# A change to a kernel

A Trainium2 kernel in Tile for eight cores. Each change is traced through the code before it is run; then its result is given, and at the end why.

## The inputs

From the reference program:

~~~python
D_MODEL = 1024
BATCH = 1
SEQ = 1024
DEPTH = 1
CHUNK = 64
MIX_WIDTH = D_MODEL
POOL_WIDTH = MIX_WIDTH // 2
POOL_WINDOWS = (2, 4, 8, 16)
POOL_GROUPS = len(POOL_WINDOWS)
POOL_GROUP_DIM = POOL_WIDTH // POOL_GROUPS
HGRN_WIDTH = MIX_WIDTH - POOL_WIDTH
HGRN_EXPAND = 128
HGRN_HEADS = HGRN_WIDTH // HGRN_EXPAND
HGRN_DK = HGRN_EXPAND
HGRN_DV = HGRN_WIDTH // HGRN_HEADS
IN_COLS = POOL_WIDTH + 4 * HGRN_WIDTH
D_FF = 2816
CONV_WIDTH = 3
LN_EPS = 1e-5
RMS_EPS = 1e-6
ALPHA = (2.0 * DEPTH) ** 0.25
BETA = (8.0 * DEPTH) ** -0.25
kernel_name = "hymba_pool_hgrn2_deepnorm_block"
_first_inputs = setup_float32
_narrow_inputs = setup_float32
~~~

The reference program's inputs, by name, type and shape, before any split over the cores:

~~~text
x: bfloat16 [1, 1024, 1024]
w_in: bfloat16 [1, 1024, 2560]
pool_w: bfloat16 [1, 4, 128, 128]
pool_scale: bfloat16 [1, 512]
hgrn_lb: bfloat16 [2, 512]
hgrn_gnorm: bfloat16 [1, 128]
w_out: bfloat16 [1, 1024, 1024]
ln1_g: bfloat16 [1, 1024]
ln1_b: bfloat16 [1, 1024]
w_up: bfloat16 [1, 1024, 5632]
conv_w: bfloat16 [1, 3, 5632]
conv_b: bfloat16 [1, 5632]
w_down: bfloat16 [1, 2816, 1024]
ln2_g: bfloat16 [1, 1024]
ln2_b: bfloat16 [1, 1024]
~~~

## The kernel

This version passes the check below. Parts that the changes do not touch are left out, as marked.

~~~python
import numpy as np
import ml_dtypes
from concourse import mybir
import concourse.bass as bass
from concourse.kernels.custom_comms.mesh import tile_mesh_allgather_device, tile_mesh_alltoall_device
A = mybir.ActivationFunctionType
O = mybir.AluOpType
BF = mybir.dt.bfloat16
F32 = mybir.dt.float32
U16 = mybir.dt.uint16
ds = bass.ds
G8 = [list(range(8))]
ALPHA = 2.0 ** 0.25
# ... lines 14 to 22 left out
    def span(lo, hi):
        return ((tau > lo) & (tau <= hi)).astype(np.float32)
    r8 = (tt // 8) * 8 + 3
    mats = [np.eye(128, dtype=np.float32), span(r8, tt) - span(tt, r8)]
    masks = [((tau // 8 == tt // 8) & (tau <= tt)).astype(np.float32)]
    for H in (8, 16, 32, 64):
        s0 = (tt // (2 * H)) * 2 * H
        r = s0 + H - 1
        mats.append(np.where(tt > r, span(r, tt), span(tt, r)))
        masks.append(((tau >= s0) & (tau <= r) & (tt > r)).astype(np.float32))
    mats.append((tau <= tt).astype(np.float32))
    mats.append((tau > tt).astype(np.float32))
    return np.concatenate(mats + masks, axis=1).astype(ml_dtypes.bfloat16)
NMAT = 8
def _core_consts():
    out = np.zeros((8, 128, 5 * 128), np.float32)
    t = np.arange(128)
    for c in range(8):
        h, j = c // 2, c % 2
        w = WINDOWS[h]
        tau, tt = t[:, None], t[None, :]
        band = ((tau <= tt) & (tau > tt - w)).astype(np.float32)
        diag = band / w - np.eye(128)
        first = band / np.minimum(tt + 1, w) - np.eye(128)
        cross = ((tau - 128) > tt - w).astype(np.float32) / w
        halo = np.zeros((128, 128), np.float32)
        halo[:16] = cross[112:]
        out[c, :, 0:128] = first if j == 0 else diag
        out[c, :, 128:256] = diag
        out[c, :, 256:384] = cross
        out[c, :, 384:512] = 0.0 if j == 0 else halo
        out[c, :, 512:640] = halo
    return out.astype(ml_dtypes.bfloat16)
def _flags():
    f = np.zeros((8, 128, 2), np.float32)
    for c in range(8):
        f[c, :, 0] = c % 2
    return f
def kernel(tc, ins, outs):
    nc = tc.nc
    V, S, G, T = nc.vector, nc.scalar, nc.gpsimd, nc.tensor
    D = nc.sync
    pid = nc.partition_id()
    h = nc.snap(pid // 2)
    j = nc.snap(pid % 2)
    x, w_in = ins["x"], ins["w_in"]
    gc_d = nc.inline_tensor(_global_consts(), name="gconst")
    cc_d = nc.inline_tensor(_core_consts(), name="cconst")
    fl_d = nc.inline_tensor(_flags(), name="fconst")
    from contextlib import ExitStack
    with ExitStack() as es:
        cp = es.enter_context(tc.sbuf_pool(name="cp", bufs=1))
        wp = es.enter_context(tc.sbuf_pool(name="wp", bufs=2))
        ps = es.enter_context(tc.psum_pool(name="ps", bufs=1))
        xin = [cp.tile([128, 2, 1024], BF, name=f"xin{w}") for w in range(2)]
        xh = [cp.tile([16, 1024], BF, name=f"xh{w}") for w in range(2)]
        gcst = cp.tile([128, (NMAT + NLEV) * 128], BF, name="gcst")
        w_f = cp.tile([128, 8, 128], BF, name="w_f")
        w_qg = cp.tile([128, 8, 256], BF, name="w_qg")
        w_ix = cp.tile([128, 8, 256], BF, name="w_ix")
        lbB = cp.tile([128, 2, 128], BF, name="lbB")
        prm = cp.tile([10, 128], BF, name="prm")
        flg = cp.tile([128, 2], F32, name="flg")
        ccst = cp.tile([128, 5 * 128], BF, name="ccst")
        pw = cp.tile([128, 128], BF, name="pw")
        cw = cp.tile([8, 352], BF, name="cw")
        w_out = cp.tile([128, 8, 512], BF, name="w_outt")
        xres = cp.tile([128, 2, 512], BF, name="xres")
        w_up = cp.tile([128, 2, 8, 352], BF, name="w_upt")
        rowB = cp.tile([128, 4, 512], BF, name="rowB")
        w_dn = cp.tile([128, 8, 3, 512], BF, name="w_dnt")
        wiv = w_in[0].rearrange("(k p) n -> p k n", p=128)
        def load_win(dst, base):
            D.dma_start(out=dst, in_=wiv[:, :, ds(h * 128 + base, 128)])
        def load_x(w):
            for b in range(2):
                D.dma_start(out=xin[w][:, b], in_=x[0, ds(j * 256 + 512 * w + 128 * b, 128), :])
        warm = cp.tile([1, 8], F32, name="warm")
        V.memset(warm[:], 0.0)
        S.preload_act_table_set("natural_log_exp_and_others")
# ... lines 103 to 124 stand in the diff
        def bulk_load(out, in_, lag=2):
            i_ = D.dma_start(out=out, in_=in_)
            if len(bulk) >= lag:
                tc.add_manual_dep(i_.ins, bulk[-lag].ins.name, mybir.DependencyInfo(mybir.DependencyClass.Sync, mybir.DependencyReason.DATA), reason="pace bulk loads")
            bulk.append(i_)
        wov = ins["w_out"][0].rearrange("(k p) n -> p k n", p=128)
        for k in range(0, 8, 2):
            bulk_load(w_out[:, k:k + 2], wov[:, k:k + 2, ds(j * 512, 512)])
        for w in range(2):
            for jj in range(2):
                D.dma_start(out=xres[64 * jj:64 * jj + 64, w, :], in_=x[0, ds(h * 64 + 512 * w + 256 * jj, 64), ds(j * 512, 512)])
        wuv = ins["w_up"][0].rearrange("(k p) n -> p k n", p=128)
        for k in range(0, 8, 2):
            for part in range(2):
                bulk_load(w_up[:, part, k:k + 2], wuv[:, k:k + 2, ds(pid * 352 + 2816 * part, 352)])
        for part in range(2):
            D.dma_start(out=cw[4 * part:4 * part + 3, :], in_=ins["conv_w"][0, :, ds(pid * 352 + 2816 * part, 352)])
            D.dma_start(out=cw[4 * part + 3:4 * part + 4, :], in_=ins["conv_b"][:, ds(pid * 352 + 2816 * part, 352)])
        for k, nm in enumerate(("ln1_g", "ln1_b")):
            bulk_load(rowB[:, k, :], ins[nm][:, ds(j * 512, 512)].to_broadcast([128, 512]))
        wdv = ins["w_down"][0].rearrange("(r f) n -> f r n", f=352)
        def late_loads(after):
            bulk.append(after)
            bulk.append(after)
            for r in range(0, 8, 2):
                for m in range(3):
                    n = 128 if m < 2 else 96
                    bulk_load(w_dn[:n, r:r + 2, m, :], wdv[128 * m:128 * m + n, r:r + 2, ds(j * 512, 512)])
            for k, nm in enumerate(("ln2_g", "ln2_b")):
                bulk_load(rowB[:, 2 + k, :], ins[nm][:, ds(j * 512, 512)].to_broadcast([128, 512]))
        def mat(k, n=1):
            return gcst[:, k * 128:(k + n) * 128]
        ident = mat(0)
        ones_t = cp.tile([128, 128], BF, name="ones_t")
        V.memset(ones_t[:], 1.0)
        ones_m = ones_t[:]
# ... lines 161 to 168 stand in the diff
            pw_ = ps.tile([128, 512], F32, name="pwarm", tag="u", bufs=3)
            for _ in range(n):
                T.matmul(pw_[:].rearrange("p (a b) -> p a b", a=4), lhsT=ones_m, rhs=ones_m.unsqueeze(1).to_broadcast([128, 4, 128]), start=True, stop=True)
        def bc2(ap):
            return ap.unsqueeze(1).to_broadcast([128, 2, 128])
        lr_ = cp.tile([128, 4, 128], F32, name="lrow")
        lbr = cp.tile([128, 2, 128], F32, name="lbr")
# ... lines 176 to 183 stand in the diff
            V.tensor_scalar(out=lw_[:, 0], in0=lr_[:, 0], scalar1=-1.0, scalar2=40.0, op0=O.mult, op1=O.min)
            S.activation(out=lr_[:, 2], in_=lr_[:, 1], func=A.Exp)
            S.activation(out=lw_[:, 1], in_=lw_[:, 0], func=A.Exp)
            S.activation(out=lr_[:, 3], in_=lr_[:, 2], func=A.Ln, bias=1.0)
# ... lines 188 to 197 stand in the diff
            V.tensor_copy(out=prmT[:, lo:hi], in_=pp[:, lo:hi])
        cwT = cp.tile([128, 24], F32, name="cwT")
        def conv_params():
            pp = ps.tile([128, 24], BF, name="ppc", tag="m", bufs=1)
            for m in range(3):
                n = 128 if m < 2 else 96
                T.transpose(pp[0:n, 8 * m:8 * m + 8], cw[:, 128 * m:128 * m + n], ident[0:8, 0:8])
            V.tensor_copy(out=cwT[:, 0:16], in_=pp[:, 0:16])
            V.tensor_copy(out=cwT[0:96, 16:24], in_=pp[0:96, 16:24])
        def cvp(m, part, k):
            n = 128 if m < 2 else 96
            return cwT[0:n, 8 * m + 4 * part + k:8 * m + 4 * part + k + 1]
        st_state = {}
        def stage1(w, res):
            xT = wp.tile([128, 8, 272], BF, name="xT")
            for b in range(2):
                pt = ps.tile([128, 8, 128], BF, name="pt", tag="s1", bufs=4)
                for k in range(8):
                    T.transpose(pt[:, k, :], xin[w][:, b, 128 * k:128 * k + 128], ident)
                V.tensor_copy(out=xT[:, 0:4, 16 + 128 * b:144 + 128 * b], in_=pt[:, 0:4])
# ... lines 218 to 292 stand in the diff
                pes.append(pe)
                if bank < 3:
                    for b in range(2):
                        T.matmul(pe[:, :, b, :], lhsT=lh[:, b], rhs=mat(2 * bank, 2).rearrange("p (l t) -> p l t", l=2), start=True, stop=True)
                else:
                    for b in range(2):
                        T.matmul(pe[:, 0, b, :], lhsT=lh[:, b], rhs=mat(6), start=True, stop=True)
# ... lines 300 to 321 stand in the diff
            V.tensor_tensor(out=x8k[:], in0=kT[:], in1=E[:, 0, 256:512], op=O.mult)
            lev = [(x8k, x8q)]
            for li, H in enumerate((8, 16, 32, 64)):
                X = wp.tile([128, 256], BF, name=f"X{H}", bufs=1)
                Ev = E[:, 1 + li // 2, 256 * (li % 2):256 * (li % 2) + 256].rearrange("p (n s i) -> p n s i", s=2, i=H)
                Xv = X[:].rearrange("p (n s i) -> p n s i", s=2, i=H)
                V.tensor_tensor(out=Xv[:, :, 0], in0=kT[:].rearrange("p (n s i) -> p n s i", s=2, i=H)[:, :, 0], in1=Ev[:, :, 0], op=O.mult)
                V.tensor_tensor(out=Xv[:, :, 1], in0=q2[:].rearrange("p (n s i) -> p n s i", s=2, i=H)[:, :, 1], in1=Ev[:, :, 1], op=O.mult)
                lev.append((X, X))
            qP = wp.tile([128, 256], BF, name="qP", bufs=1)
            V.tensor_tensor(out=qP[:], in0=q2[:], in1=E[:, 3, 0:256], op=O.mult)
            kS = wp.tile([128, 128], BF, name="kS", bufs=1)
# ... lines 334 to 340 stand in the diff
            for l in range(NLEV):
                a_, b_ = lev[l]
                for b in range(2):
                    T.matmul(pls[l // 2][:, l % 2, b], lhsT=a_[:, 128 * b:128 * b + 128], rhs=b_[:, 128 * b:128 * b + 128], start=True, stop=True)
            p2 = pls[2][:, 1, 0]
            T.matmul(p2, lhsT=kS[:], rhs=qP[:, 128:256], start=True, stop=True)
            for l in range(NLEV):
# ... lines 348 to 354 stand in the diff
            for k in range(8):
                T.matmul(pg[:], lhsT=w_qg[:, k, 128:256], rhs=xT[:, k, 16:272], start=k == 0, stop=k == 7)
            gc_ = wp.tile([128, 256], F32, name="gc_", bufs=1)
            V.tensor_scalar(out=gc_[:], in0=pg[:], scalar1=-40.0, scalar2=None, op0=O.max)
            S.activation(out=gc_[:], in_=gc_[:], func=A.Exp, scale=-1.0)
            S.activation(out=gc_[:], in_=gc_[:], func=A.Ln, bias=1.0)
# ... lines 361 to 371 stand in the diff
                    T.matmul(pxp[:, b], lhsT=xT[:, k, 16 + 128 * b:144 + 128 * b], rhs=w_ix[:, k, 128:256], start=k == 0, stop=k == 7)
            pxh = ps.tile([16, 128], F32, name="pxh", tag="s1", bufs=4)
            for k in range(8):
                T.matmul(pxh[:], lhsT=xT[:, k, 0:16], rhs=w_ix[:, k, 128:256], start=k == 0, stop=k == 7)
            xp = wp.tile([128, 2, 128], BF, name="xp", bufs=1)
# ... lines 377 to 383 stand in the diff
            T.matmul(pd[:, 1], lhsT=xp[:, 1], rhs=ccst[:, 128:256], start=True, stop=False)
# ... lines 385 to 398 stand in the diff
            sin = wp.tile([128, 128], BF, name="sin")
            dd = wp.tile([128, 1], F32, name="dd")
            if w == 0:
                V.tensor_scalar(out=sin[:], in0=s0, scalar1=flg[:, 0:1], scalar2=None, op0=O.mult)
            else:
                ss = st_state["S"]
                V.scalar_tensor_tensor(out=dd[:], in0=sv2[:, 0, 128:129], scalar=-1.0, in1=sv2[:, 0, 129:130], op0=O.add, op1=O.add)
# ... lines 406 to 411 stand in the diff
            T.matmul(po[:, 128:256], lhsT=v[:, 1], rhs=P[:, 1], start=True, stop=False)
            T.matmul(po[:, 128:256], lhsT=v[:, 0], rhs=P2[:], start=False, stop=False)
# ... lines 414 to 428 stand in the diff
            res["y", w] = yrv
            if w == 0:
                V.tensor_tensor(out=dd[:], in0=sv2[:, 1, 128:129], in1=sv2[:, 1, 129:130], op=O.add)
# ... lines 432 to 441 stand in the diff
            tile_mesh_allgather_device(tc, sr[:], sv[:], "R p f -> S p R f", replica_groups=G8, stream="n")
            yield
            pr = wp.tile([128, 2, 2], F32, name=f"pr{nm}")
            V.tensor_copy(out=pr[:], in_=sr[:, ds(2 * h, 2), :])
            q = wp.tile([128, 8], F32, name=f"nq{nm}")
            V.tensor_tensor(out=q[:, 0:2], in0=pr[:, 0], in1=pr[:, 1], op=O.add)
            V.tensor_tensor(out=q[:, 2:3], in0=pr[:, 0, 0:1], in1=pr[:, 1, 0:1], op=O.subtract)
            V.tensor_tensor(out=q[:, 3:4], in0=q[:, 2:3], in1=q[:, 2:3], op=O.mult)
            V.scalar_tensor_tensor(out=q[:, 4:5], in0=q[:, 3:4], scalar=0.5, in1=q[:, 1:2], op0=O.mult, op1=O.add)
            V.tensor_scalar(out=q[:, 5:6], in0=q[:, 0:1], scalar1=0.5, scalar2=None, op0=O.mult)
            S.activation(out=q[:, 6:7], in_=q[:, 4:5], func=A.Ln, scale=0.5, bias=eps[:, 1:2])
            S.activation(out=q[:, 7:8], in_=q[:, 6:7], func=A.Exp, scale=-0.5)
            zn = wp.tile([128, 512], BF, name=f"zn{nm}")
            V.tensor_scalar(out=zn[:], in0=z[:], scalar1=q[:, 5:6], scalar2=q[:, 7:8], op0=O.subtract, op1=O.mult)
# ... lines 456 to 469 stand in the diff
            for k in range(4):
                T.transpose(pz[:, k], zn[:, 128 * k:128 * k + 128], ident)
            for k in range(4):
                if k % 2 == 0:
                    V.tensor_scalar(out=hs[:, k], in0=pz[:, k], scalar1=prmT[:, 2 + k:3 + k], scalar2=prmT[:, 6 + k:7 + k], op0=O.mult, op1=O.add)
                else:
                    S.activation(out=hs[:, k], in_=pz[:, k], func=A.Identity, scale=prmT[:, 2 + k:3 + k], bias=prmT[:, 6 + k:7 + k])
            hT = wp.tile([128, 8, 4, 128], BF, name="hT", tag="big8")
            tile_mesh_allgather_device(tc, hT[:].rearrange("p r k t -> p r (k t)"), hs[:].rearrange("p k t -> p (k t)"), "R p f -> S p R f", replica_groups=G8, stream="h")
            hr = wp.tile([128, 512], BF, name="hr", bufs=1)
            G.tensor_tensor(out=hr[:], in0=zn[:], in1=rowB[:, 0], op=O.mult)
            hr2 = wp.tile([128, 512], F32, name="hr2")
            G.tensor_tensor(out=hr2[:], in0=hr[:], in1=rowB[:, 1], op=O.add)
            res["h", w] = hT
            res["r", w] = hr2
            yield
        tails = {}
# ... lines 487 to 496 stand in the diff
                    pu = ps.tile([128, 512], F32, name="pu", tag="u", bufs=3)
                    for kt in range(8):
                        c_, k = kt // 4, kt % 4
# ... lines 500 to 505 stand in the diff
                    else:
                        G.tensor_copy(out=u[:n, 0:2], in_=tails[m, part][:n, :])
                    S.copy(out=u[:n, 2:514], in_=pu[:n, :])
                    if w == 0:
                        tl = cp.tile([128, 2], BF, name=f"tl{m}{part}")
                        G.tensor_copy(out=tl[:n, :], in_=u[:n, 512:514])
                        tails[m, part] = tl
# ... lines 513 to 552 stand in the diff
            ob = wp.tile([128, 512], BF, name="ob")
            V.tensor_tensor(out=ob[:], in0=o1[:], in1=rowB[:, 3], op=O.add)
            oall = wp.tile([128, 8, 512], BF, name="oall", tag="big8")
            tile_mesh_allgather_device(tc, oall[:], ob[:], "R p f -> S p R f", replica_groups=G8, stream="o")
            for jj in range(2):
                dst = outs[0][0, 512 * w + 256 * jj:512 * w + 256 * jj + 256, :].rearrange("(b i) (c n) -> i b c n", b=4, c=2)
                D.dma_start(out=dst, in_=oall[64 * jj:64 * jj + 64].rearrange("p (b c) n -> p b c n", c=2))
            yield
        res = {}
        gens = {}
        stages = {1: stage1, 2: stage2, 3: stage3, 4: stage4}
        def adv(st, w, n=1):
            if (st, w) not in gens:
                gens[st, w] = stages[st](w, res)
            if isinstance(n, str):
                while next(gens[st, w]) != n:
                    pass
            else:
                for _ in range(n):
# ... lines 572 to 603 stand in the diff
~~~

## The check

Each version is built for the chip and then run in the instruction-level simulator with its race detector on. The run must end, and the outputs must be finite and agree with the reference within bounds. A version can fail by a data race, a semaphore race, a deadlock, NaN or inf, wrong values, a read of memory that it has not written, or a refusal by the build. The simulator fills memory that was never written with NaN and refuses most reads of bytes that still belong to an earlier tile. Tile gives a tile its slot at its first write; tiles of one tag take their slots in the order in which the code first writes them, while other ready work may be reordered; a deadlock over slots is found when the kernel is built.

## Change 1, to the kernel above

~~~diff
--- before.py
+++ after.py
@@ -103,22 +103,22 @@
         S.activation(out=warm[:, 0:2], in_=warm[:, 2:4], func=A.Exp)
         D.dma_start(out=gcst[:, 0:128], in_=gc_d[:, 0:128])
         load_x(0)
+        D.dma_start(out=xh[0][:], in_=x[0, ds(j * 240, 16), :])
         S.dma_start(out=lbB[:], in_=ins["hgrn_lb"][:, ds(h * 128, 128)].unsqueeze(0).to_broadcast([128, 2, 128]))
         load_win(w_f[:], 1024)
         load_win(w_ix[:, :, 0:128], 1536)
         load_win(w_qg[:, :, 0:128], 512)
         D.dma_start(out=gcst[:, 128:1024], in_=gc_d[:, 128:1024])
+        load_x(1)
+        D.dma_start(out=xh[1][:], in_=x[0, ds(j * 256 + 496, 16), :])
         load_win(w_qg[:, :, 128:256], 2048)
         D.dma_start(out=gcst[:, 1024:], in_=gc_d[:, 1024:])
         load_win(w_ix[:, :, 128:256], 0)
-        D.dma_start(out=xh[0][:], in_=x[0, ds(j * 240, 16), :])
         D.dma_start(out=prm[0:1, :], in_=ins["hgrn_gnorm"][:, :])
         D.dma_start(out=prm[1:2, :], in_=ins["pool_scale"][:, ds(h * 128, 128)])
         D.dma_start(out=flg[:], in_=fl_d[ds(pid, 1), :, :].rearrange("o p f -> (o p) f"))
         D.dma_start(out=ccst[:], in_=cc_d[ds(pid, 1), :, :].rearrange("o p f -> (o p) f"))
         D.dma_start(out=pw[:], in_=ins["pool_w"][0, ds(h, 1), :, :].rearrange("o p f -> (o p) f"))
-        load_x(1)
-        D.dma_start(out=xh[1][:], in_=x[0, ds(j * 256 + 496, 16), :])
         D.dma_start(out=prm[2:6, :], in_=ins["ln1_g"][0, ds(j * 512, 512)].rearrange("(k p) -> k p", p=128))
         D.dma_start(out=prm[6:10, :], in_=ins["ln1_b"][0, ds(j * 512, 512)].rearrange("(k p) -> k p", p=128))
         bulk = []
@@ -161,8 +161,6 @@
         def mask(l):
             return gcst[:, (NMAT + l) * 128:(NMAT + l + 1) * 128].bitcast(U16).unsqueeze(1).to_broadcast([128, 2, 128])
         eps = cp.tile([128, 3], F32, name="eps")
-        one_f = cp.tile([1, 1], F32, name="one_f")
-        V.memset(one_f[:], 1.0)
         V.memset(eps[:, 0:1], 1e-6)
         V.memset(eps[:, 1:2], 1e-5)
         def dense(n):
@@ -176,8 +174,6 @@
         lw_ = cp.tile([128, 3, 128], F32, name="lw_")
         lbRow, omlRow = lbr[:, 0], lbr[:, 1]
         prmT = cp.tile([128, 12], F32, name="prmT")
-        lq = cp.tile([128, 1], F32, name="lq")
-        l1mlb = lq[:, 0:1]
         def lb_rows():
             V.tensor_tensor(out=lr_[:, 0], in0=lbB[:, 1], in1=lbB[:, 0], op=O.subtract)
             V.tensor_scalar(out=lr_[:, 1], in0=lr_[:, 0], scalar1=40.0, scalar2=None, op0=O.min)
@@ -188,10 +184,6 @@
             S.activation(out=lw_[:, 2], in_=lw_[:, 1], func=A.Ln, bias=1.0)
             S.activation(out=lbr[:, 0], in_=lr_[:, 3], func=A.Exp, scale=-1.0)
             S.activation(out=lbr[:, 1], in_=lw_[:, 2], func=A.Exp, scale=-1.0)
-        def lb_col():
-            pc = ps.tile([128, 1], F32, name="pc", tag="m", bufs=1)
-            T.matmul(pc[:], lhsT=lw_[0:1, 2, :], rhs=one_f[0:1, :], start=True, stop=True)
-            V.tensor_scalar(out=lq[:], in0=pc[:], scalar1=-1.0, scalar2=None, op0=O.mult)
         def params(lo, hi):
             pp = ps.tile([128, 16], BF, name="pp", tag="m", bufs=1)
             T.transpose(pp[:, 0:hi], prm[0:hi, :], ident[0:hi, 0:hi])
@@ -218,75 +210,56 @@
                 S.copy(out=xT[:, 4:8, 16 + 128 * b:144 + 128 * b], in_=pt[:, 4:8])
                 if w == 0 and b == 0:
                     lb_rows()
+            pth = ps.tile([128, 8, 16], BF, name="pth", tag="s1", bufs=4)
+            for k in range(8):
+                T.transpose(pth[:, k, :], xh[w][:, 128 * k:128 * k + 128], ident[0:16, 0:16])
+            V.tensor_copy(out=xT[:, :, 0:16], in_=pth[:])
             yield "xT"
             pf = ps.tile([128, 2, 128], F32, name="pf", tag="s1", bufs=4)
             for b in range(2):
                 for k in range(8):
                     T.matmul(pf[:, b], lhsT=xT[:, k, 16 + 128 * b:144 + 128 * b], rhs=w_f[:, k], start=k == 0, stop=k == 7)
-            pfT = ps.tile([128, 256], F32, name="pfT", tag="s1", bufs=4)
+            pi = ps.tile([128, 2, 128], F32, name="pi", tag="s1", bufs=4)
+            for b in range(2):
+                for k in range(8):
+                    T.matmul(pi[:, b], lhsT=xT[:, k, 16 + 128 * b:144 + 128 * b], rhs=w_ix[:, k, 0:128], start=k == 0, stop=k == 7)
+            pq = ps.tile([128, 256], F32, name="pq", tag="s1", bufs=4)
             for k in range(8):
-                T.matmul(pfT[:], lhsT=w_f[:, k], rhs=xT[:, k, 16:272], start=k == 0, stop=k == 7)
+                T.matmul(pq[:], lhsT=w_qg[:, k, 0:128], rhs=xT[:, k, 16:272], start=k == 0, stop=k == 7)
             fc = wp.tile([128, 2, 128], F32, name="fc", bufs=1)
             V.tensor_scalar(out=fc[:], in0=pf[:], scalar1=-40.0, scalar2=None, op0=O.max)
             e1 = wp.tile([128, 2, 128], F32, name="e1", bufs=1)
             S.activation(out=e1[:], in_=fc[:], func=A.Exp, scale=-1.0)
             L1 = wp.tile([128, 2, 128], F32, name="L1", bufs=1)
             S.activation(out=L1[:], in_=e1[:], func=A.Ln, bias=1.0)
-            fcT = wp.tile([128, 256], F32, name="fcT", bufs=1)
-            V.tensor_scalar(out=fcT[:], in0=pfT[:], scalar1=-40.0, scalar2=None, op0=O.max)
             le = wp.tile([128, 2, 128], F32, name="le", bufs=1)
             V.tensor_tensor(out=le[:], in0=e1[:], in1=bc2(lbRow), op=O.mult)
-            eT = wp.tile([128, 256], F32, name="eT", bufs=1)
-            S.activation(out=eT[:], in_=fcT[:], func=A.Exp, scale=-1.0)
             L2 = le
             S.activation(out=L2[:], in_=le[:], func=A.Ln, bias=1.0)
-            LT = eT
-            S.activation(out=LT[:], in_=eT[:], func=A.Ln, bias=1.0)
             sn = wp.tile([128, 2, 128], F32, name="sn", bufs=1)
-            G.tensor_tensor(out=sn[:], in0=fc[:], in1=L1[:], op=O.add)
+            V.tensor_tensor(out=sn[:], in0=fc[:], in1=L1[:], op=O.add)
+            kx = sn
+            S.activation(out=kx[:], in_=sn[:], func=A.Exp, scale=-1.0)
             lh = wp.tile([128, 2, 128], BF, name="lh", bufs=1)
             V.tensor_tensor(out=lh[:], in0=L2[:], in1=L1[:], op=O.subtract)
+            kn = wp.tile([128, 2, 128], BF, name="kn", bufs=1)
+            V.tensor_tensor(out=kn[:], in0=kx[:], in1=bc2(omlRow), op=O.mult)
+            v = wp.tile([128, 2, 128], BF, name="v", bufs=1)
+            S.copy(out=v[:], in_=pi[:])
             yield "f"
-            pi = ps.tile([128, 256], F32, name="pi", tag="u", bufs=3)
-            for b in range(2):
-                for k in range(8):
-                    T.matmul(pi[:, 128 * b:128 * b + 128], lhsT=xT[:, k, 16 + 128 * b:144 + 128 * b], rhs=w_ix[:, k, 0:128], start=k == 0, stop=k == 7)
-            if w == 0:
-                lb_col()
-            pq = ps.tile([128, 256], F32, name="pq", tag="u", bufs=3)
-            for k in range(8):
-                T.matmul(pq[:], lhsT=w_qg[:, k, 0:128], rhs=xT[:, k, 16:272], start=k == 0, stop=k == 7)
-            v = wp.tile([128, 2, 128], BF, name="v", bufs=1)
-            S.copy(out=v[:].rearrange("p b t -> p (b t)"), in_=pi[:])
-            sT = wp.tile([128, 256], F32, name="sT", bufs=1)
-            V.tensor_tensor(out=sT[:], in0=fcT[:], in1=LT[:], op=O.add)
-            kT = wp.tile([128, 256], BF, name="kT", bufs=1)
-            S.activation(out=kT[:], in_=sT[:], func=A.Exp, scale=-1.0, bias=l1mlb)
-            yield "i"
-            pn = ps.tile([128, 258], F32, name="pn", tag="s1", bufs=4)
-            pn2 = pn[:, 0:256].rearrange("p (b t) -> p b t", b=2)
+            pn = ps.tile([128, 258], F32, name="pn", tag="u", bufs=3)
             T.matmul(pn[:, 0:128], lhsT=mat(7), rhs=lh[:, 0], start=True, stop=False)
             T.matmul(pn[:, 0:128], lhsT=ones_m, rhs=lh[:, 1], start=False, stop=True)
             T.matmul(pn[:, 128:256], lhsT=mat(7), rhs=lh[:, 1], start=True, stop=True)
             T.matmul(pn[:, 256:257], lhsT=lh[:, 0], rhs=ones_t[:, 0:1], start=True, stop=False)
             T.matmul(pn[:, 256:257], lhsT=lh[:, 1], rhs=ones_t[:, 0:1], start=False, stop=True)
             E = wp.tile([128, 4, 512], BF, name="E", bufs=1)
-            pe0 = ps.tile([128, 2, 128], F32, name="pe0", tag="s1", bufs=4)
+            pe0 = ps.tile([128, 2, 128], F32, name="pe0", tag="u", bufs=3)
             for b in range(2):
                 T.matmul(pe0[:, b, :], lhsT=lh[:, b], rhs=mat(1), start=True, stop=True)
-            dn = wp.tile([128, 2, 128], F32, name="dn", bufs=1)
-            V.tensor_tensor(out=dn[:], in0=pn2, in1=sn[:], op=O.subtract)
-            en = dn
-            S.activation(out=en[:], in_=dn[:], func=A.Exp)
-            snd = wp.tile([128, 130], BF, name="snd")
-            dt_ = wp.tile([128, 1], F32, name="dt_")
-            S.activation(out=dt_[:], in_=pn[:, 256:257], func=A.Exp)
-            qc = wp.tile([128, 256], F32, name="qc", bufs=1)
-            V.tensor_scalar(out=qc[:], in0=pq[:], scalar1=-40.0, scalar2=None, op0=O.max)
-            kh = wp.tile([128, 2, 128], BF, name="kh", bufs=1)
-            V.tensor_tensor(out=kh[:], in0=en[:], in1=bc2(omlRow), op=O.mult)
-            S.activation(out=E[:, 0, 0:256], in_=pe0[:].rearrange("p b t -> p (b t)"), func=A.Exp)
-            S.activation(out=E[:, 0, 256:512], in_=pe0[:].rearrange("p b t -> p (b t)"), func=A.Exp, scale=-1.0)
+            pkT = ps.tile([128, 2, 128], BF, name="pkT", tag="m", bufs=1)
+            for b in range(2):
+                T.transpose(pkT[:, b], kn[:, b], ident)
             pes = []
             for bank in range(1, 4):
                 pe = ps.tile([128, 2, 2, 128], F32, name="pe", tag="s1", bufs=4)
@@ -300,22 +273,35 @@
                     T.matmul(pe[:, 1, 0, :], lhsT=lh[:, 0], rhs=mat(7), start=True, stop=True)
                     T.matmul(pe[:, 1, 1, :], lhsT=lh[:, 1], rhs=mat(6), start=True, stop=False)
                     T.matmul(pe[:, 1, 1, :], lhsT=lh[:, 0], rhs=ones_m, start=False, stop=True)
+            en = wp.tile([128, 256], F32, name="en", bufs=1)
+            S.activation(out=en[:], in_=pn[:, 0:256], func=A.Exp)
+            dt_ = wp.tile([128, 1], F32, name="dt_")
+            S.activation(out=dt_[:], in_=pn[:, 256:257], func=A.Exp)
+            qc = wp.tile([128, 256], F32, name="qc", bufs=1)
+            V.tensor_scalar(out=qc[:], in0=pq[:], scalar1=-40.0, scalar2=None, op0=O.max)
+            kh = wp.tile([128, 2, 128], BF, name="kh", bufs=1)
+            V.tensor_tensor(out=kh[:], in0=en[:].rearrange("p (b t) -> p b t", b=2), in1=kn[:], op=O.mult)
+            S.activation(out=E[:, 0, 0:256], in_=pe0[:].rearrange("p b t -> p (b t)"), func=A.Exp)
+            S.activation(out=E[:, 0, 256:512], in_=pe0[:].rearrange("p b t -> p (b t)"), func=A.Exp, scale=-1.0)
+            S.activation(out=qc[:], in_=qc[:], func=A.Exp, scale=-1.0)
+            S.activation(out=qc[:], in_=qc[:], func=A.Ln, bias=1.0)
+            S.activation(out=qc[:], in_=qc[:], func=A.Exp, scale=-1.0)
+            kT = wp.tile([128, 256], BF, name="kT", bufs=1)
+            V.tensor_copy(out=kT[:], in_=pkT[:].rearrange("p b t -> p (b t)"))
+            snd = wp.tile([128, 130], BF, name="snd")
             V.tensor_copy(out=snd[:, 128:129], in_=dt_[:])
             V.tensor_tensor(out=snd[:, 129:130], in0=dt_[:], in1=snd[:, 128:129], op=O.subtract)
-            pS = ps.tile([128, 128], F32, name="pS", tag="s1", bufs=4)
+            yield "s1"
+            pS = ps.tile([128, 128], F32, name="pS", tag="u", bufs=3)
             for b in range(2):
                 T.matmul(pS[:], lhsT=kh[:, b], rhs=v[:, b], start=b == 0, stop=b == 1)
             V.tensor_copy(out=snd[:, 0:128], in_=pS[:])
             srv = wp.tile([128, 8, 130], BF, name="srv")
             tile_mesh_allgather_device(tc, srv[:], snd[:], "R p f -> S p R f", replica_groups=G8, stream="st")
-            S.activation(out=qc[:], in_=qc[:], func=A.Exp, scale=-1.0)
-            S.activation(out=qc[:], in_=qc[:], func=A.Ln, bias=1.0)
-            S.activation(out=qc[:], in_=qc[:], func=A.Exp, scale=-1.0)
             q2 = wp.tile([128, 256], BF, name="q2", bufs=1)
             V.tensor_tensor(out=q2[:], in0=pq[:], in1=qc[:], op=O.mult)
             for bank in range(1, 4):
                 S.activation(out=E[:, bank], in_=pes[bank - 1][:].rearrange("p l b t -> p (l b t)"), func=A.Exp)
-            yield "st"
             x8q = wp.tile([128, 256], BF, name="x8q", bufs=1)
             V.tensor_tensor(out=x8q[:], in0=q2[:], in1=E[:, 0, 0:256], op=O.mult)
             x8k = wp.tile([128, 256], BF, name="x8k", bufs=1)
@@ -334,7 +320,7 @@
             V.tensor_tensor(out=kS[:], in0=kT[:, 0:128], in1=E[:, 3, 256:384], op=O.mult)
             qt = wp.tile([128, 128], BF, name="qt", bufs=1)
             V.tensor_tensor(out=qt[:], in0=q2[:, 128:256], in1=E[:, 3, 384:512], op=O.mult)
-            yield "X"
+            yield "s2"
             P = wp.tile([128, 2, 128], BF, name="P")
             G.memset(P[:], 0.0)
             pls = [ps.tile([128, 2, 2, 128], F32, name="pl", tag="s1", bufs=4) for _ in range(3)]
@@ -348,7 +334,7 @@
                 V.copy_predicated(out=P[:], mask=mask(l), data=pls[l // 2][:, l % 2])
             P2 = wp.tile([128, 128], BF, name="P2", bufs=1)
             S.copy(out=P2[:], in_=p2)
-            yield "sc"
+            yield "s3"
             if w == 0:
                 params(0, 2)
             pg = ps.tile([128, 256], F32, name="pg", tag="s1", bufs=4)
@@ -361,11 +347,6 @@
             S.activation(out=gc_[:], in_=gc_[:], func=A.Exp, scale=-1.0)
             gate = wp.tile([128, 256], BF, name="gate")
             V.scalar_tensor_tensor(out=gate[:], in0=pg[:], scalar=prmT[:, 0:1], in1=gc_[:], op0=O.mult, op1=O.mult)
-            yield "g"
-            pth = ps.tile([128, 8, 16], BF, name="pth", tag="s1", bufs=4)
-            for k in range(8):
-                T.transpose(pth[:, k, :], xh[w][:, 128 * k:128 * k + 128], ident[0:16, 0:16])
-            V.tensor_copy(out=xT[:, :, 0:16], in_=pth[:])
             pxp = ps.tile([128, 2, 128], F32, name="pxp", tag="s1", bufs=4)
             for b in range(2):
                 for k in range(8):
@@ -377,7 +358,7 @@
             S.copy(out=xp[:], in_=pxp[:])
             xph = wp.tile([16, 128], BF, name="xph")
             S.copy(out=xph[:], in_=pxh[:])
-            yield "xp"
+            yield "s4"
             pd = ps.tile([128, 2, 128], F32, name="pd", tag="s1", bufs=4)
             T.matmul(pd[:, 0], lhsT=xp[:, 0], rhs=ccst[:, 0:128] if w == 0 else ccst[:, 128:256], start=True, stop=False)
             T.matmul(pd[:, 0], lhsT=xph[:], rhs=ccst[0:16, 384:512] if w == 0 else ccst[0:16, 512:640], start=False, stop=True)
@@ -385,14 +366,13 @@
             T.matmul(pd[:, 1], lhsT=xp[:, 0], rhs=ccst[:, 256:384], start=False, stop=True)
             dT = wp.tile([128, 2, 128], BF, name="dT", bufs=1)
             S.copy(out=dT[:], in_=pd[:])
-            yield "pd"
+            yield "s6"
             py = ps.tile([128, 256], F32, name="py", tag="s1", bufs=4)
             T.matmul(py[:], lhsT=pw[:], rhs=dT[:].rearrange("p b t -> p (b t)"), start=True, stop=True)
             ysend = wp.tile([128, 8, 2, 64], BF, name="ysend")
             def dup(ap):
                 return ap.rearrange("p (b i) -> p b i", b=4).unsqueeze(2).to_broadcast([128, 4, 2, 64])
             S.activation(out=ysend[:, :, 0, :].rearrange("p (b c) i -> p b c i", c=2), in_=dup(py[:]), func=A.Copy, scale=prmT[:, 1:2])
-            yield "py"
             sv2 = wp.tile([128, 2, 130], BF, name="sv2")
             V.tensor_copy(out=sv2[:], in_=srv[:, ds(2 * h, 2), :])
             s0, s1 = sv2[:, 0, 0:128], sv2[:, 1, 0:128]
@@ -406,6 +386,7 @@
                 t1 = wp.tile([128, 128], F32, name="t1s", bufs=1)
                 V.scalar_tensor_tensor(out=t1[:], in0=ss[:], scalar=dd[:], in1=s0, op0=O.mult, op1=O.add)
                 V.scalar_tensor_tensor(out=sin[:], in0=t1[:], scalar=flg[:, 0:1], in1=ss[:], op0=O.mult, op1=O.add)
+            yield "s7"
             po = ps.tile([128, 256], F32, name="po", tag="s1", bufs=4)
             T.matmul(po[:, 0:128], lhsT=v[:, 0], rhs=P[:, 0], start=True, stop=False)
             T.matmul(po[:, 0:128], lhsT=sin[:], rhs=qP[:, 0:128], start=False, stop=True)
@@ -414,15 +395,15 @@
             T.matmul(po[:, 128:256], lhsT=sin[:], rhs=qt[:], start=False, stop=True)
             o2 = wp.tile([128, 256], BF, name="o2", bufs=1)
             S.activation(out=o2[:], in_=po[:], func=A.Square)
+            t2 = wp.tile([128, 256], BF, name="t2", bufs=1)
+            V.tensor_tensor(out=t2[:], in0=po[:], in1=gate[:], op=O.mult)
+            yield "s8"
             pm = ps.tile([128, 256], F32, name="pm", tag="s1", bufs=4)
             T.matmul(pm[:], lhsT=ones_m, rhs=o2[:], start=True, stop=True)
-            yield "po"
             lr = wp.tile([128, 256], F32, name="lr", bufs=1)
             S.activation(out=lr[:], in_=pm[:], func=A.Ln, scale=1.0 / 128, bias=eps[:, 0:1])
             rs = wp.tile([128, 256], F32, name="rs", bufs=1)
             S.activation(out=rs[:], in_=lr[:], func=A.Exp, scale=-0.5)
-            t2 = wp.tile([128, 256], BF, name="t2", bufs=1)
-            V.tensor_tensor(out=t2[:], in0=po[:], in1=gate[:], op=O.mult)
             V.tensor_tensor(out=ysend[:, :, 1, :].rearrange("p (b c) i -> p b c i", c=2), in0=dup(t2[:]), in1=dup(rs[:]), op=O.mult)
             yrv = wp.tile([128, 2, 8, 64], BF, name="yrv")
             tile_mesh_alltoall_device(tc, yrv[:], ysend[:], "R p S a i -> S p a R i", replica_groups=G8, stream="y")
@@ -432,10 +413,17 @@
                 ss = wp.tile([128, 128], F32, name="ss")
                 V.scalar_tensor_tensor(out=ss[:], in0=s0, scalar=dd[:], in1=s1, op0=O.mult, op1=O.add)
                 st_state["S"] = ss
-            yield "y"
-        def norm(z, nm, res):
-            bs = wp.tile([128, 6], F32, name=f"bs{nm}")
-            V.bn_stats(out=bs[:], in_=z[:])
+            yield "s9"
+        def halves(w, nm, res, lhs, rhs, resid, z, tags):
+            bs = wp.tile([128, 2, 6], F32, name=f"bs{nm}")
+            for c_ in range(2):
+                pz_ = ps.tile([128, 256], F32, name=f"pz{nm}", tag=tags[c_], bufs={"m": 1, "s1": 4, "u": 3}[tags[c_]])
+                for i_, (l_, r_) in enumerate(zip(lhs, rhs)):
+                    T.matmul(pz_[:], lhsT=l_, rhs=r_[:, 256 * c_:256 * c_ + 256], start=i_ == 0, stop=i_ == len(lhs) - 1)
+                V.scalar_tensor_tensor(out=z[:, 256 * c_:256 * c_ + 256], in0=resid[:, 256 * c_:256 * c_ + 256], scalar=ALPHA, in1=pz_[:], op0=O.mult, op1=O.add)
+                V.bn_stats(out=bs[:, c_], in_=z[:, 256 * c_:256 * c_ + 256])
+            return bs
+        def norm(z, bs, nm, res):
             sv = wp.tile([128, 2], F32, name=f"sv{nm}")
             V.bn_aggr(out=sv[:], in_=bs[:])
             sr = wp.tile([128, 8, 2], F32, name=f"sr{nm}")
@@ -456,14 +444,10 @@
             res[0] = zn
         def stage2(w, res):
             yrv = res["y", w]
-            px = ps.tile([128, 512], F32, name="px", tag="m", bufs=1)
-            for a in range(2):
-                for hh in range(4):
-                    T.matmul(px[:], lhsT=yrv[:, a, 2 * hh:2 * hh + 2, :].rearrange("p r i -> p (r i)"), rhs=w_out[:, 4 * a + hh, :], start=a + hh == 0, stop=a * 4 + hh == 7)
             z = wp.tile([128, 512], F32, name="z", bufs=1)
-            V.scalar_tensor_tensor(out=z[:], in0=xres[:, w, :], scalar=ALPHA, in1=px[:], op0=O.mult, op1=O.add)
+            bs = halves(w, "1", res, [yrv[:, a, 2 * hh:2 * hh + 2, :].rearrange("p r i -> p (r i)") for a in range(2) for hh in range(4)], [w_out[:, i, :] for i in range(8)], xres[:, w, :], z, ("m", "s1"))
             r_ = {}
-            yield from norm(z, "1", r_)
+            yield from norm(z, bs, "1", r_)
             zn = r_[0]
             hs = wp.tile([128, 4, 128], BF, name="hs")
             pz = ps.tile([128, 4, 128], BF, name="pz", tag="m", bufs=1)
@@ -487,10 +471,7 @@
         mark = []
         def stage3(w, res):
             hT = res["h", w]
-            asend = wp.tile([128, 8, 3, 128], BF, name="asend", bufs=1)
-            if True:
-                G.memset(asend[96:128, :, 2, :], 0.0)
-            accs = {}
+            accs = res["acc", w] = {}
             for m in range(3):
                 n = 128 if m < 2 else 96
                 for part in range(2):
@@ -500,6 +481,7 @@
                         rhs = hT[:, :, k, :].rearrange("p (b c) (j i) -> p c j b i", c=2, j=2)[:, c_]
                         mm = T.matmul(pu[:n, :], lhsT=w_up[:, part, kt, 128 * m:128 * m + n], rhs=rhs, start=kt == 0, stop=kt == 7)
                     mark.append(mm)
+                    yield "mm"
                     u = wp.tile([128, 514], BF, name="u", bufs=3)
                     if w == 0:
                         G.memset(u[:n, 0:2], 0.0)
@@ -513,40 +495,38 @@
                     m2 = wp.tile([128, 512], BF, name="m2")
                     S.activation(out=m2[:n, :], in_=pu[:n, :], func=A.Identity, scale=cvp(m, part, 2), bias=cvp(m, part, 3))
                     m0 = wp.tile([128, 512], BF, name="m0")
-                    (G if part == 1 else V).tensor_scalar(out=m0[:n, :], in0=u[:n, 0:512], scalar1=cvp(m, part, 0), scalar2=None, op0=O.mult)
+                    V.tensor_scalar(out=m0[:n, :], in0=u[:n, 0:512], scalar1=cvp(m, part, 0), scalar2=None, op0=O.mult)
                     m1 = wp.tile([128, 512], BF, name="m1")
                     V.tensor_scalar(out=m1[:n, :], in0=u[:n, 1:513], scalar1=cvp(m, part, 1), scalar2=None, op0=O.mult)
                     s_ = wp.tile([128, 512], BF, name="s_")
-                    V.tensor_tensor(out=s_[:n, :], in0=m2[:n, :], in1=m1[:n, :], op=O.add)
+                    V.tensor_tensor(out=s_[:n, :], in0=m0[:n, :], in1=m1[:n, :], op=O.add)
                     ac = wp.tile([128, 512], BF, name=f"ac{part}", bufs=3)
-                    V.tensor_tensor(out=ac[:n, :], in0=s_[:n, :], in1=m0[:n, :], op=O.add)
+                    V.tensor_tensor(out=ac[:n, :], in0=s_[:n, :], in1=m2[:n, :], op=O.add)
                     accs[m, part] = ac
-                    yield
-            for m in range(3):
-                n = 128 if m < 2 else 96
-                ga = wp.tile([128, 512], BF, name="ga")
-                S.activation(out=ga[:n, :], in_=accs[m, 0][:n, :], func=A.Gelu_apprx_tanh)
-                for jj in range(2):
-                    o_ = asend[:n, :, m, 64 * jj:64 * jj + 64].rearrange("p (b c) i -> p b c i", c=2)
-                    def dp(t_):
-                        return t_[:n, 256 * jj:256 * jj + 256].rearrange("p (b i) -> p b i", b=4).unsqueeze(2).to_broadcast([n, 4, 2, 64])
-                    V.tensor_tensor(out=o_, in0=dp(ga), in1=dp(accs[m, 1]), op=O.mult)
-                yield
-            arv = wp.tile([128, 8, 3, 128], BF, name="arv")
-            tile_mesh_alltoall_device(tc, arv[:].rearrange("p r m t -> p r (m t)"), asend[:].rearrange("p r m t -> p r (m t)"), replica_groups=G8, stream="a")
-            res["a", w] = arv
-            yield
+                    yield "ev"
+        def gate_(w, m):
+            accs = res["acc", w]
+            n = 128 if m < 2 else 96
+            ga = wp.tile([128, 512], BF, name="ga")
+            S.activation(out=ga[:n, :], in_=accs[m, 0][:n, :], func=A.Gelu_apprx_tanh)
+            asend = wp.tile([128, 8, 128], BF, name=f"asend{m}", bufs=1)
+            if m == 2:
+                G.memset(asend[96:128], 0.0)
+            for jj in range(2):
+                o_ = asend[:n, :, 64 * jj:64 * jj + 64].rearrange("p (b c) i -> p b c i", c=2)
+                def dp(t_):
+                    return t_[:n, 256 * jj:256 * jj + 256].rearrange("p (b i) -> p b i", b=4).unsqueeze(2).to_broadcast([n, 4, 2, 64])
+                V.tensor_tensor(out=o_, in0=dp(ga), in1=dp(accs[m, 1]), op=O.mult)
+            arv = wp.tile([128, 8, 128], BF, name=f"arv{m}")
+            tile_mesh_alltoall_device(tc, arv[:], asend[:], replica_groups=G8, stream=f"a{m}")
+            res["a", w, m] = arv
         def stage4(w, res):
-            arv, hr2 = res["a", w], res["r", w]
-            pz2 = ps.tile([128, 512], F32, name="pz2", tag="m", bufs=1)
-            for R in range(8):
-                for m in range(3):
-                    n = 128 if m < 2 else 96
-                    T.matmul(pz2[:], lhsT=arv[:n, R, m, :], rhs=w_dn[:n, R, m, :], start=R + m == 0, stop=R == 7 and m == 2)
+            hr2 = res["r", w]
             z2 = wp.tile([128, 512], F32, name="z2", bufs=1)
-            V.scalar_tensor_tensor(out=z2[:], in0=hr2[:], scalar=ALPHA, in1=pz2[:], op0=O.mult, op1=O.add)
+            sel = [(m, R, 128 if m < 2 else 96) for m in range(3) for R in range(8)]
+            bs = halves(w, "2", res, [res["a", w, m][:n, R, :] for m, R, n in sel], [w_dn[:n, R, m, :] for m, R, n in sel], hr2, z2, ("m", "u"))
             r_ = {}
-            yield from norm(z2, "2", r_)
+            yield from norm(z2, bs, "2", r_)
             zn2 = r_[0]
             o1 = wp.tile([128, 512], BF, name="o1", bufs=1)
             V.tensor_tensor(out=o1[:], in0=zn2[:], in1=rowB[:, 2], op=O.mult)
@@ -572,32 +552,43 @@
                     next(gens[st, w], None)
         E_ = mybir.EngineType
         with tc.manual_schedule(engines={E_.PE, E_.Activation, E_.DVE}):
+            def U(w, n, what):
+                for _ in range(n):
+                    adv(3, w, what)
             dense(10)
-            adv(1, 0, "sc")
+            adv(1, 0, "s2")
             adv(1, 1, "xT")
-            adv(1, 0, "y")
-            adv(1, 1, "i")
+            adv(1, 0, "s4")
+            adv(1, 1, "f")
+            adv(1, 0, "s8")
+            adv(1, 1, "s1")
+            adv(1, 0, "s9")
+            adv(1, 1, "s3")
             adv(2, 0, 1)
-            adv(1, 1, "st")
             params(2, 10)
+            adv(1, 1, "s6")
             adv(2, 0, 9)
-            adv(1, 1, "sc")
+            adv(1, 1, "s9")
             conv_params()
-            adv(3, 0, 1)
+            dense(8)
+            adv(3, 0, "mm")
             late_loads(mark[0])
-            adv(1, 1, "py")
-            adv(3, 0, 1)
-            adv(1, 1, "po")
-            adv(3, 0, 1)
-            adv(1, 1, "y")
-            adv(3, 0, 1)
+            adv(3, 0, "mm")
             adv(2, 1, 1)
-            adv(3, 0, 1)
+            adv(3, 0, "mm")
+            adv(3, 0, "ev")
             adv(2, 1, 9)
-            adv(3, 0, 9)
-            adv(3, 1, 9)
-            adv(4, 0, 1)
-            adv(3, 1, 9)
+            adv(3, 0, "mm")
+            gate_(0, 0)
+            adv(3, 0, "mm")
+            adv(3, 0, "mm")
+            gate_(0, 1)
+            adv(3, 0, "ev")
+            gate_(0, 2)
+            for m in range(3):
+                adv(3, 1, "ev")
+                adv(3, 1, "ev")
+                gate_(1, m)
             S.preload_act_table_set("natural_log_exp_and_others")
             adv(4, 0, 9)
             adv(4, 1, 9)
~~~

### Trace

1. The hunks, in order.
- Loads: `xh[0]`, `load_x(1)` and `xh[1]` move earlier on the SP queue, with the same destinations and offsets.
- `one_f`, `lq`, `l1mlb` and `lb_col` are removed.
- Stage 1 front: `pth` moves ahead of `yield "xT"`. `pfT`, `fcT`, `eT` and `sT` go. `pi` and `pq` move from tag `u` to tag `s1`, and the copy into `v` now stands before `yield "f"`.
- `pn`, `pe0` and `pS` move to tag `u`. `pkT` is new in tag `m`. `kT` now comes from transposes of the new `kn`.
- Yield names other than "xT" and "f" become s1 to s4 and s6 to s9. `yield "s8"` stands ahead of `pm`.
- `halves` splits the output products into two 256-column tiles. `norm` takes `bs` as an argument.
- Stage 3 yields "mm" and "ev". `gate_` sends three exchanges, through `asend{m}` and `arv{m}`.
- The schedule at the end is rewritten, under `tc.manual_schedule(engines={E_.PE, E_.Activation, E_.DVE})`.

2. Removed names: does any read of `lq` or `one_f` survive? The only printed readers were `lb_col` and `kT[...] bias=l1mlb`, and both are gone. `lw_[:, 2]` is still read by the `lbr[:, 1]` activation. This closes.

3. New key path: are the operands legal and written first? `kx = sn` is rewritten in place by Exp. `kn` = exp(-sn) times `omlRow`, and `lb_rows()` has been called by then, at w 0, b 0. `pkT` is BF, as `kn` and `ident` are, and holds 2 x 128 x 2 = 512 bytes per partition, inside one 2 KiB bank. Its run lengths are even, so the paired two-byte writes that the Trainium skill describes in its PSUM page land at their own addresses. `kh` = exp(pn) times `kn` matches the old exp(pn - sn) times `omlRow`. This closes.

4. PSUM totals: tags `s1` (4), `u` (3) and `m` (1) make 8 banks. `pn` is 258 x 4 = 1032 bytes and `pe` is 2048 bytes, so each fits a bank. The total closes, but the time for which each slot is held has still to be traced along the new schedule.

5. First trips: `adv(1, 0, "s2")`. The `s1` first writes are pt, pt, pth, pf, pi, pq, pe, pe, pe. The evacuations of pt, pth, pf (into `fc`) and pi (into `v`) all come before the first `pe`. pq and three pe then hold the four slots. The `q2` multiply and the three `E[:, bank]` activations free them before "s2". No cycle here.

6. `adv(1, 1, "xT")` writes pt, pt and pth for window 1 and evacuates each at once. `xT` takes the pool default of two buffers, so window 0 keeps its own. Then `adv(1, 0, "s4")` goes through pls (three slots), P2, pg, pxp and pxh. It stops at `yield "s4"`, before `pd`. This closes.

7. `adv(1, 1, "f")` comes next. It contains:
`v = wp.tile([128, 2, 128], BF, name="v", bufs=1)` and `S.copy(out=v[:], in_=pi[:])`.
Is the single slot free? Window 0's `v` was read by pS(0), already issued. It is read again by `T.matmul(po[:, 0:128], lhsT=v[:, 0], rhs=P[:, 0], ...)` and by the two matmuls into `po[:, 128:256]`. All of these stand after `yield "s7"`. Window 0 has stopped at "s4", and those matmuls are issued only by the following call, `adv(1, 0, "s8")`.

8. Can window 1's copy wait while po(0) goes ahead? ScalarE, VectorE and TensorE are in the manual schedule, so each takes its instructions in the order of the calls. On ScalarE the order is: copy into v(1), then the window 0 work of `adv(1, 0, "s8")`, which starts with `S.copy(out=dT[:], in_=pd[:])`. On TensorE the order is pd(0), py(0), po(0). The cycle is then:
- v(1)'s copy waits for the release of v(0), whose last reader is po(0).
- po(0) stands behind py(0) on TensorE.
- py(0) has `rhs=dT[...]` and waits for the dT copy.
- The dT copy stands behind v(1)'s copy on ScalarE.
Nothing in this ring can start. The SBUF slot cannot be given to v(1).

9. Did the earlier version have this ring? There the `v` copy stood after `yield "f"`, inside "i", and `adv(1, 1, "i")` followed `adv(1, 0, "y")`, which had already issued po(0). So the fault comes from moving `v` ahead of "f" together with calling "f" for window 1 before "s8" of window 0.

10. Is there a second one, if `v` had a further slot? After `adv(1, 0, "s8")`, pd, py and po are evacuated (dT, ysend, then o2 and t2). pq(1) still holds an `s1` slot. `adv(1, 1, "s1")` writes pe three times, so pq(1) plus three pe fill all four slots. Their last readers, `q2` and the `E[:, bank]` activations, stand after `yield "s1"`. Then `adv(1, 0, "s9")` writes `pm`, with tag `s1` and bufs 4. On ScalarE `lr` reads pm and precedes the E activations. On VectorE the `ysend` product needs `rs`, which needs `lr`, and precedes `q2`. So pm waits for a slot whose release stands behind pm's own consumers. This is a second, independent ring.

11. Remaining schedule, stage 3. The mm/ev order for window 0 is mm1; ev1, mm2; ev2, mm3; ev3; mm4; gate 0; ev4, mm5; ev5, mm6; gate 1; ev6; gate 2. Each gate finds both of its parts in `accs`. `ac{part}` has three buffers, and window 1's first one reuses a tile that gate_(0, 0) has consumed. This closes.

12. `gate_` data: for m = 2 the memset covers partitions 96 to 127 and the products cover 0 to 95, so the whole of `asend2` is written before it is sent. Stage 4 reads `[:n]`. `sel` and both lists share one order, so each `arv` slice meets its `w_dn` row block. `bs` holds two groups of six, one per half, before `bn_aggr`. This closes.

13. Weighing. The ring over the one slot of `v` is met first and does not depend on timing: it follows from `bufs=1` and the fixed order on ScalarE and TensorE. The ring over the `s1` banks at `pm` comes second. The forecast is a deadlock over slots, found when the kernel is built. The remaining doubt is whether the manual schedule could let ScalarE pass over the waiting copy.

Verdict before the run: it deadlocks (chance of passing: 7 in 100).

### Result

The version deadlocked.

~~~text
concourse.bass_interp.DeadlockException: Deadlock detected!
Tile u_1080 (needed by I-1081, InstMemset from kernel.py::487) is waiting for a slot of tag 'u' (without tag= or offset=, a tile's tag is its name) of pool 'wp' (bufs=3); all of that tag's slots are held by u_1010, u_929, u_986.
Tile asend2_1328 (needed by I-1329, InstMemset from kernel.py::514) is waiting for a slot of tag 'asend2' (without tag= or offset=, a tile's tag is its name) of pool 'wp' (bufs=1); all of that tag's slots are held by asend2_1158.
Tile v_581 (needed by I-582, InstTensorCopy from kernel.py::248) is waiting for a slot of tag 'v' (without tag= or offset=, a tile's tag is its name) of pool 'wp' (bufs=1); all of that tag's slots are held by v_333.
If the tiles on a line above must be live at the same time, raise bufs= for their tag or give some of them another tag.
Core 0, ins I-589, InstTensorCopy from kernel.py::368 deadlocked waiting for instruction I-582, InstTensorCopy from kernel.py::248 to start in instruction I-589
Core 0, ins I-591, InstMatmult from kernel.py::371 deadlocked waiting for instruction I-589, InstTensorCopy from kernel.py::368 to complete in instruction I-591
Core 0, ins I-593, InstActivation from kernel.py::375 deadlocked waiting for instruction I-591, InstMatmult from kernel.py::371 to complete in instruction I-593
Core 0, ins I-593, InstActivation from kernel.py::375 deadlocked waiting for instruction I-589, InstTensorCopy from kernel.py::368 to start in instruction I-593
Core 0, ins I-600, InstMatmult from kernel.py::391 deadlocked waiting for instruction I-591, InstMatmult from kernel.py::371 to start in instruction I-600
Core 0, ins I-601, InstMatmult from kernel.py::392 deadlocked waiting for instruction I-591, InstMatmult from kernel.py::371 to start in instruction I-601
Core 0, ins I-601, InstMatmult from kernel.py::392 deadlocked waiting for instruction I-600, InstMatmult from kernel.py::391 to start in instruction I-601
[cut]
~~~

## Trying a fix

Steps 7 and 8 hold: v_581 waits for v_333, held for po at kernel.py::391 and 392; I-582 blocks the dT copy I-589, which blocks py, I-591. `v` needs two buffers. Step 10's ring also holds, so `pm` needs a bank outside `s1`. The message is cut.

~~~diff
--- before.py
+++ after.py
@@ -245,5 +245,5 @@
             kn = wp.tile([128, 2, 128], BF, name="kn", bufs=1)
             V.tensor_tensor(out=kn[:], in0=kx[:], in1=bc2(omlRow), op=O.mult)
-            v = wp.tile([128, 2, 128], BF, name="v", bufs=1)
+            v = wp.tile([128, 2, 128], BF, name="v", bufs=2)
             S.copy(out=v[:], in_=pi[:])
             yield "f"
@@ -399,5 +399,5 @@
             V.tensor_tensor(out=t2[:], in0=po[:], in1=gate[:], op=O.mult)
             yield "s8"
-            pm = ps.tile([128, 256], F32, name="pm", tag="s1", bufs=4)
+            pm = ps.tile([128, 256], F32, name="pm", tag="u", bufs=3)
             T.matmul(pm[:], lhsT=ones_m, rhs=o2[:], start=True, stop=True)
             lr = wp.tile([128, 256], F32, name="lr", bufs=1)
~~~

Two buffers cover both windows of `v`, for 512 more bytes per partition, less than the removed `fcT`, `eT` and `sT` gave back. `pm` takes a `u` bank: `pn` and `pe0` of window 1 are read before its yield "s1", so those banks are free. PSUM stays at eight banks. The waits on `u` and `asend2` look like followers of the stopped queues. The remaining risk is a later fault in the three new exchanges or in `bn_aggr` over two groups. Chance of passing: 84 in 100.

The patched version passed the check.

The run confirms that the two patched lines together let the build order everything and the outputs agree; the patched version was not run on a chip. The patch cures the fault and keeps the whole change, for 512 bytes per partition and `pm` sharing the `u` banks. The try says "held for po at kernel.py::391 and 392", but 392 reads `sin` and `qP`, not `v`. No run tested `v` doubled without the `pm` hunk, so the need for that hunk rests on reading the code, as in step 10, and not on a run.

## Why change 1 failed

The rule comes from the account of Tile under "The check" and from the message: a tile takes its slot at its first write, and the slot is freed only after the last access to the old tile. Before the change the copy into `v` stood after `yield "f"`, and `adv(1, 0, "y")` came before `adv(1, 1, "i")`. By the trace the same rule holds for the `s1` banks.

On a chip. The build stops while the instructions are being ordered, so no program exists and nothing reaches a chip.

The trace in hindsight. The forecast was right, by the real cause. Steps 7 and 8 decided it.

Step 10 found a second ring at `pm`. The patched version gives `pm` a bank of tag `u`, so it lacks that ring; a version with only `v` doubled was not run.

The result settles step 13's doubt: ScalarE does not pass over the waiting copy.

To carry over. When a write to a `bufs=1` tile moves ahead of a yield, check in the rewritten manual schedule that the previous window's last reader of that tile is issued before the call that now reaches the write, or that neither this reader nor anything it waits for stands behind the write or behind work that waits for the write. With more buffers the same check applies to the tile whose slot the write must take. Recount the slots of each tag held across every yield in the same way.
